# A change to a kernel

A Trainium2 kernel in Tile. Each change is traced through the code before it is run; then its result is given, and at the end why.

## The inputs

From the reference program:

~~~python
D_MODEL = 1024
BATCH = 1
SEQ = 512
DEPTH = 2
HEAD_DIM = 64
HG_HEADS = 4
HG_WIDTH = HG_HEADS * HEAD_DIM
HG_CHUNK = 64
ATT_HEADS = 8
ATT_KV_HEADS = 2
ATT_WIDTH = ATT_HEADS * HEAD_DIM
ATT_KV_WIDTH = ATT_KV_HEADS * HEAD_DIM
WINDOW = 128
ROPE_THETA = 10000.0
SG_GROUPS = 4
SG_WIDTH = SG_GROUPS * HEAD_DIM
SG_CHUNK = 128
MIX_WIDTH = HG_WIDTH + ATT_WIDTH + SG_WIDTH
IN_SPLITS = (HG_WIDTH, HG_WIDTH, HG_WIDTH, HG_WIDTH,
             ATT_WIDTH, ATT_KV_WIDTH, ATT_KV_WIDTH,
             SG_WIDTH, SG_WIDTH)
IN_WIDTH = sum(IN_SPLITS)
D_FF = 2816
PLE_DIM = 256
N_NORMS = 8
EPS = 1e-6
MASK_VALUE = -1e30
LB_FLOOR = 1e-30
kernel_name = "hybrid_hgrn2_swa_sink_sgu_macaron"
_drawn_inputs = setup_inputs
def setup_inputs(seed: int = 0) -> dict:
    key = jax.random.key(seed)
    ks = jax.random.split(key, 20)
    def nrm(k, shape, scale):
        return jax.random.normal(k, shape, jnp.float32) * scale
    x = nrm(ks[0], (BATCH, SEQ, D_MODEL), 1.0)
    p = nrm(ks[1], (DEPTH, BATCH, SEQ, PLE_DIM), 1.0)
    positions = (jnp.arange(SEQ, dtype=jnp.int32)[None, :]
                 + jax.random.randint(ks[2], (BATCH, 1), 0, 1024, dtype=jnp.int32))
    return {
        "x": x,
        "p": p,
        "positions": positions,
        "norm_gains": 1.0 + nrm(ks[3], (DEPTH, N_NORMS, D_MODEL), 0.05),
        "w_in": nrm(ks[4], (DEPTH, D_MODEL, IN_WIDTH), D_MODEL ** -0.5),
        "w_out": nrm(ks[5], (DEPTH, MIX_WIDTH, D_MODEL), MIX_WIDTH ** -0.5),
        "ffn1_gate_up": nrm(ks[6], (DEPTH, D_MODEL, 2 * D_FF), D_MODEL ** -0.5),
        "ffn1_down": nrm(ks[7], (DEPTH, D_FF, D_MODEL), D_FF ** -0.5),
        "ffn2_gate_up": nrm(ks[8], (DEPTH, D_MODEL, 2 * D_FF), D_MODEL ** -0.5),
        "ffn2_down": nrm(ks[9], (DEPTH, D_FF, D_MODEL), D_FF ** -0.5),
        "hgrn_lb_logits": nrm(ks[10], (DEPTH, HG_WIDTH), 0.5),
        "hgrn_norm_gain": 1.0 + nrm(ks[11], (DEPTH, HEAD_DIM), 0.05),
        "attn_sinks": nrm(ks[12], (DEPTH, ATT_HEADS), 0.5),
        "sg_ln_gain": 1.0 + nrm(ks[13], (DEPTH, SG_WIDTH), 0.05),
        "sg_spatial_w": nrm(ks[14], (DEPTH, SG_GROUPS, SG_CHUNK, SG_CHUNK), SG_CHUNK ** -0.5),
        "sg_spatial_b": 1.0 + nrm(ks[15], (DEPTH, SG_GROUPS, SG_CHUNK), 0.1),
        "ple_proj": nrm(ks[16], (DEPTH, PLE_DIM, D_MODEL), PLE_DIM ** -0.5),
        "ple_gate": nrm(ks[17], (DEPTH, D_MODEL, D_MODEL), D_MODEL ** -0.5),
    }
def setup_inputs(seed=0):
    import zlib
    import numpy as np
    out = dict(_drawn_inputs(seed))
    spreads = {}
    factors = {'attn_sinks': 7.766, 'sg_ln_gain': 3.297, 'hgrn_norm_gain': 3.585}
    for name, (base, spread) in spreads.items():
        noise = np.random.default_rng([zlib.crc32(name.encode()), seed]).standard_normal(out[name].shape)
        drawn = base * np.exp(spread * noise) if base else spread * noise
        out[name] = __import__('jax').numpy.asarray(drawn.astype(out[name].dtype))
    for name, factor in factors.items():
        out[name] = (out[name] * factor).astype(out[name].dtype)
    return out
~~~

## The kernel

This version passes the check below.

~~~python
import math
from contextlib import ExitStack
import numpy as np
import concourse.bass as bass
import concourse.tile as tile
from concourse import mybir
from concourse._compat import with_exitstack
F32 = mybir.dt.float32
F32R = mybir.dt.float32r
I32 = mybir.dt.int32
U8 = mybir.dt.uint8
BF16 = mybir.dt.bfloat16
AF = mybir.ActivationFunctionType
ALU = mybir.AluOpType
AX = mybir.AxisListType
PSUM = bass.MemoryType.PSUM
P = 128
D = 1024
S = 512
NT = S // P
KD = D // P
DFF = 2816
KF = DFF // P
EPS = 1e-6
NLEV = 7
TINY = 1e-30
CUT = 2.0 ** -60
ALL = slice(None)
def shape_constants():
    c = {}
    c["c_ident"] = np.eye(P, dtype=np.float32)
    rot = np.zeros((P, P), np.float32)
    for b in range(0, P, 64):
        for d in range(32):
            rot[b + d + 32, b + d] = -1.0
            rot[b + d, b + d + 32] = 1.0
    c["c_rot"] = rot
    inv = (np.float64(10000.0) ** (-(np.arange(32, dtype=np.float32)) / np.float32(32)).astype(np.float64)).astype(np.float32)
    c["c_inv"] = np.tile(inv, 4).reshape(P, 1)
    spans = np.zeros((P, 8, P), np.float32)
    lmask = np.zeros((P, NLEV, 64), np.float32)
    tt = np.arange(P)
    for lv in range(NLEV):
        s = 64 >> lv
        for t in range(P):
            mid = t // (2 * s) * 2 * s + s
            if t >= mid:
                spans[mid:t + 1, lv, t] = 1.0
            else:
                spans[t + 1:mid, lv, t] = 1.0
        second = tt[(tt // s) % 2 == 1]
        for i, t in enumerate(second):
            base = t // (2 * s) * 2 * s
            lmask[base:base + s, lv, i] = 1
    spans[:, 7, :] = (tt[:, None] <= tt[None, :])
    c["c_spans"] = spans.reshape(P, 8 * P)
    c["c_lmask"] = lmask.reshape(P, NLEV * 64)
    band = np.full((P, 2 * P), -1e30, np.float32)
    for q in range(P):
        band[q, q + 1:q + P + 1] = 0.0
    c["c_band"] = band
    c["c_triu"] = np.triu(np.ones((P, P), np.float32))
    hm = np.zeros((P, 2), np.float32)
    hm[:64, 0] = 1.0
    hm[64:, 1] = 1.0
    c["c_hm"] = hm
    return c
@with_exitstack
def kernel_body(ctx: ExitStack, tc: tile.TileContext, a: dict, out: bass.AP, phases=None):
    nc = tc.nc
    seq = phases or [(l, f) for l in range(2) for f in ("ffn1", "mix", "ffn2", "ple")]
    const = ctx.enter_context(tc.tile_pool(name="const", bufs=1))
    hpool = ctx.enter_context(tc.tile_pool(name="hpool", bufs=1))
    hT_pool = ctx.enter_context(tc.tile_pool(name="hT", bufs=4))
    wpool = ctx.enter_context(tc.tile_pool(name="w", bufs=5))
    small = ctx.enter_context(tc.tile_pool(name="small", bufs=8))
    psum = ctx.enter_context(tc.tile_pool(name="psum", bufs=2, space=PSUM))
    bpool = ctx.enter_context(tc.tile_pool(name="boundary", bufs=1))
    upool = ctx.enter_context(tc.tile_pool(name="tiles", bufs=1))
    U_BUFS = {"l": 25, "o": 4, "t": 9, "r": 5}
    def ctile(name, shape, dt=F32, bufs=1):
        return const.tile(shape, dt, tag=name, name=name, bufs=bufs)
    PS_BUFS = {"pg": 2, "pm": 4, "pt": 2}
    def ps(name, tag):
        return psum.tile([P, 512], F32, tag=tag, name=name, bufs=PS_BUFS[tag])
    def ut(name, tag, dt=F32):
        return upool.tile([P, 512], dt, tag=tag, name=name, bufs=U_BUFS[tag])
    def bt(name):
        return ut(name, "r")
    def sm(name, w=1, tag="n"):
        return small.tile([P, 8], F32, tag="sm" + tag, name=name)[:, :w]
    def load_const(name, src, shape=None, dt=F32):
        t = ctile(name, shape or list(src.shape), dt)
        nc.sync.dma_start(t[:], src)
        return t
    ident = load_const("ident", a["c_ident"])
    h = []
    for t in range(NT):
        ht = hpool.tile([P, D], F32, tag=f"h{t}", name=f"h{t}")
        nc.sync.dma_start(ht[:], a["x"][0, t * P:(t + 1) * P, :])
        h.append(ht)
    mhalf = ctile("mhalf", [P, 8])
    nc.vector.memset(mhalf[:], -0.5)
    WST = 2
    lo_turn = [0]
    LOMOD = 1000
    def split_lo(out_, in_, hi):
        lo_turn[0] += 1
        eng = nc.gpsimd if lo_turn[0] % LOMOD == 1 else nc.vector
        eng.tensor_tensor(out=out_, in0=in_, in1=hi.bitcast(F32), op=ALU.subtract)
    def load_w(view, k=None, utag=None):
        st = wpool.tile([P, 1024], F32, tag="wst", name="wst", bufs=WST)
        nc.sync.dma_start(st[:].rearrange("p (a b) -> p a b", a=k) if k else st[:], view)
        if utag:
            his = [ut("uwh", utag, F32R) for _ in range(2)]
            los = [ut("uwl", utag, F32R) for _ in range(2)]
            for n in range(2):
                nc.scalar.copy(his[n][:], st[:, n * 512:(n + 1) * 512])
                split_lo(los[n][:], st[:, n * 512:(n + 1) * 512], his[n][:])
            return lambda c, w=512: (his[c // 512][:, c % 512:c % 512 + w], los[c // 512][:, c % 512:c % 512 + w])
        hi = wpool.tile([P, 1024], F32R, tag="whi", name="whi")
        lo = wpool.tile([P, 1024], F32R, tag="wlo", name="wlo")
        nc.scalar.copy(hi[:], st[:])
        split_lo(lo[:], st[:], hi[:])
        return lambda c, w=512: (hi[:, c:c + w], lo[:, c:c + w])
    def pow_mhalf(v, w=1, tag="n"):
        r = sm("r", w, tag)
        nc.gpsimd.tensor_tensor(out=r, in0=v, in1=mhalf[:, :w], op=ALU.pow)
        return r
    HN = [slice(0, 512), slice(512, 1024)]
    def load_gain(l, i):
        g = []
        for n in range(2):
            g.append(bpool.tile([P, 512], F32, tag="gain", name=f"gain{l}{i}{n}", bufs=4))
            nc.sync.dma_start(g[n][:], a["norm_gains"][l, i:i + 1, HN[n]].to_broadcast([P, 512]))
        return g
    def post_tile(t, parts, g, scale):
        sums = sm("ssq", 2)
        tmp = [bt("tmp") for _ in range(2)]
        v = sm("v")
        for n in range(2):
            nc.scalar.activation(tmp[n][:], parts[n], AF.Square, accum_out=sums[:, n:n + 1])
            if n:
                nc.vector.tensor_scalar(out=v, in0=sums[:, 0:1], scalar1=sums[:, 1:2], scalar2=D * EPS, op0=ALU.add, op1=ALU.add)
            nc.vector.scalar_tensor_tensor(out=tmp[n][:], in0=parts[n], scalar=scale, in1=g[n][:],
                                           op0=ALU.mult, op1=ALU.mult)
        r = pow_mhalf(v)
        for n in range(2):
            nc.vector.scalar_tensor_tensor(out=h[t][:, HN[n]], in0=tmp[n][:], scalar=r, in1=h[t][:, HN[n]],
                                     op0=ALU.mult, op1=ALU.add)
    def new_hT(name):
        his = [hT_pool.tile([P, 4, S], F32R, tag="hT", name=f"{name}h{i}") for i in range(2)]
        los = [hT_pool.tile([P, 4, S], F32R, tag="hT", name=f"{name}l{i}") for i in range(2)]
        return his, los
    def pre_tile(t, g, hT):
        his, los = hT
        ss = sm("ss", 2)
        hn = [bt("hn") for _ in range(2)]
        for n in range(2):
            nc.scalar.activation(hn[n][:], h[t][:, HN[n]], AF.Square, accum_out=ss[:, n:n + 1])
        v = sm("v")
        nc.vector.tensor_scalar(out=v, in0=ss[:, 0:1], scalar1=ss[:, 1:2], scalar2=D * EPS, op0=ALU.add, op1=ALU.add)
        r = pow_mhalf(v)
        for n in range(2):
            nc.vector.scalar_tensor_tensor(out=hn[n][:], in0=h[t][:, HN[n]], scalar=r, in1=g[n][:], op0=ALU.mult, op1=ALU.mult)
        for q in range(2):
            pt = ps("ptr", "pt")
            for j in range(4):
                nc.tensor.transpose(pt[:, j * P:(j + 1) * P], hn[q][:, j * P:(j + 1) * P], ident[:])
            p3 = pt[:].rearrange("p (j s) -> p j s", j=4)
            hi = his[q][:, :, t * P:(t + 1) * P]
            nc.scalar.copy(hi, p3)
            nc.vector.tensor_tensor(out=los[q][:, :, t * P:(t + 1) * P], in0=p3, in1=hi.bitcast(F32), op=ALU.subtract)
    def split_ps(pt, name, tag):
        hi, lo = ut(name + "h", tag, F32R), ut(name + "l", tag, F32R)
        nc.scalar.copy(hi[:], pt)
        nc.vector.tensor_tensor(out=lo[:], in0=pt, in1=hi[:].bitcast(F32), op=ALU.subtract)
        return hi, lo
    def mm3(acc, lhs, rhs, first, last):
        (lh, ll), (rh, rl) = lhs, rhs
        nc.tensor.matmul(acc, lh, rh, start=first, stop=False)
        nc.tensor.matmul(acc, lh, rl, start=False, stop=False)
        nc.tensor.matmul(acc, ll, rh, start=False, stop=last)
    def cut(pair, sl):
        return pair[0][:, sl], pair[1][:, sl]
    def hT_k(hT, k, tok):
        return hT[0][k // 4][:, k % 4, tok], hT[1][k // 4][:, k % 4, tok]
    def tsl(t):
        return slice(t * P, (t + 1) * P)
    TAIL = 3
    chains = []
    HALVES = [slice(0, 256), slice(256, 512)]
    def ffn(l, w_gu, w_down, i, ends, hook):
        def load_gu(mp):
            w = {}
            for q in range(2):
                for gu in range(2):
                    c0 = gu * DFF + mp * 256
                    w[gu, q] = load_w(w_gu[q * 512:(q + 1) * 512, c0:c0 + 256].rearrange("(k p) c -> p k c", p=P), 4)
            return w
        w = load_gu(0)
        yield
        hT = hTs[i]
        gT = [None] * KF
        for mp in range(KF // 2):
            parts = HALVES if mp == 0 else [slice(0, 512)]
            tags = [("pg", "pm"), ("pm", "pt")][mp % 2]
            acc = {(m, gu): ps(f"gu{m}{gu}", tags[m]) for m in range(2) for gu in range(2)}
            for tok in parts:
                for m in range(2):
                    for gu in range(2):
                        for k in range(KD):
                            mm3(acc[m, gu][:, tok], w[gu, k // 4]((k % 4) * 256 + m * P, P),
                                hT_k(hT, k, tok), k == 0, k == KD - 1)
                    if tok.stop == 512:
                        gT[mp * 2 + m] = ut("g", "l")
                        sg = ut("sg", "r")
                        nc.scalar.activation(sg[:], acc[m, 0][:], AF.Silu)
                        nc.vector.tensor_tensor(out=gT[mp * 2 + m][:], in0=acc[m, 1][:], in1=sg[:], op=ALU.mult)
            if mp + 1 < KF // 2:
                w = load_gu(mp + 1)
        hook()
        gpost, npre = ends()
        ORD = {0: "pt", 1: "pg", 2: "pm", 3: "pm"}
        accs = {(t, n): ps(f"acc{t}{n}", ORD[t]) for t in range(NT) for n in range(2)}
        ws, gs = {}, {}
        for k in range(KF):
            ws[k] = load_w(w_down[k * P:(k + 1) * P, :])
            gh, gl = ut("gh", "t", F32R), ut("gl", "t", F32R)
            nc.scalar.copy(gh[:], gT[k][:])
            nc.vector.tensor_tensor(out=gl[:], in0=gT[k][:], in1=gh[:].bitcast(F32), op=ALU.subtract)
            gs[k] = gh, gl
            if k < KF - TAIL:
                for t in range(NT):
                    for n in range(2):
                        mm3(accs[t, n][:], cut(gs[k], tsl(t)), ws[k](n * 512), k == 0, False)
        for t in range(NT):
            tail = [(n, k) for n in range(2) for k in range(KF - TAIL, KF)]
            for n, k in (sorted(tail, key=lambda x: x[1]) if t == NT - 1 else tail):
                mm3(accs[t, n][:], cut(gs[k], tsl(t)), ws[k](n * 512), False, k == KF - 1)
        for t in range(NT):
            chains.append((t, [accs[t, n][:] for n in range(2)], gpost, 16.0, npre))
    def ple(l, i, ends):
        wp = [load_w(a["ple_proj"][l, k * P:(k + 1) * P, :], utag="l") for k in range(2)]
        raw = [ut("praw", "r") for _ in range(2)]
        for j in range(2):
            nc.sync.dma_start(raw[j][:].rearrange("p (t c) -> p t c", t=2),
                              a["p"][l, 0, j * 256:(j + 1) * 256, :].rearrange("(t p) c -> p t c", p=P))
        pT = []
        for k in range(2):
            pt = ps("ppT", "pm")
            for t in range(NT):
                nc.tensor.transpose(pt[:, tsl(t)], raw[t // 2][:, (t % 2) * 256 + k * P:(t % 2) * 256 + (k + 1) * P], ident[:])
            pT.append(split_ps(pt[:], "pT", "t"))
        wg = [load_w(a["ple_gate"][l, k * P:(k + 1) * P, :], utag="l" if k < 3 else None) for k in range(KD)]
        yield
        hT = hTs[i]
        gpost, npre = ends()
        for t in range(NT):
            pj = [ps("pj", "pm") for n in range(2)]
            gt = [ps("gate", "pg") for n in range(2)]
            for n in range(2):
                for k in range(2):
                    mm3(pj[n][:], cut(pT[k], tsl(t)), wp[k](n * 512), k == 0, k == 1)
            ks = list(range(KD)) if t < NT - 1 else [3, 4, 5, 6, 7, 0, 1, 2]
            steps = [(n, k) for n in range(2) for k in ks]
            if t == NT - 1:
                steps = [(n, k) for k in ks[:5] for n in range(2)] + [(n, k) for n in range(2) for k in ks[5:]]
            for n, k in steps:
                mm3(gt[n][:], hT_k(hT, k, tsl(t)), wg[k](n * 512), k == ks[0], k == ks[-1])
            ys = []
            for n in range(2):
                y = ut("y", "t")
                nc.scalar.activation(y[:], gt[n][:], AF.Sigmoid)
                nc.vector.tensor_tensor(out=y[:], in0=pj[n][:], in1=y[:], op=ALU.mult)
                ys.append(y[:])
            if t < NT - 1:
                post_tile(t, ys, gpost, 32.0)
                npre(t)
        chains.append((NT - 1, ys, gpost, 32.0, npre))
    mixers = any(f == "mix" for _, f in seq)
    C = {}
    def mix_setup():
        for n in ("rot", "hm", "band", "inv"):
            C[n] = load_const(n, a["c_" + n])
        C["lmask"] = ctile("lmask", [P, NLEV * 64], U8)
        lm = ut("lmst", "r")
        nc.sync.dma_start(lm[:, :NLEV * 64], a["c_lmask"])
        nc.vector.tensor_copy(C["lmask"][:], lm[:, :NLEV * 64])
        C["spans"] = ctile("spans", [P, 8 * P], F32R)
        for i in range(2):
            st = ut("spst", "r")
            nc.sync.dma_start(st[:], a["c_spans"][:, i * 512:(i + 1) * 512])
            nc.vector.tensor_copy(C["spans"][:, i * 512:(i + 1) * 512], st[:])
        lb = ctile("lb", [P, 8, 4])
        lg = ctile("lg", [P, 4])
        nc.sync.dma_start(lg[:].rearrange("p (l c) -> p l c", l=2), a["hgrn_lb_logits"].rearrange("l (c p) -> p l c", p=P))
        mx, e, sm_, pr = ctile("lbm", [P, 2]), ctile("lbe", [P, 4]), ctile("lbs", [P, 2]), ctile("lbp", [P, 4])
        nc.vector.tensor_tensor(out=mx[:], in0=lg[:, 0:2], in1=lg[:, 2:4], op=ALU.max)
        for l in range(2):
            nc.vector.tensor_tensor(out=e[:, 2 * l:2 * l + 2], in0=lg[:, 2 * l:2 * l + 2], in1=mx[:], op=ALU.subtract)
        pl = nc.scalar.preload_act_table_set("natural_log_exp_and_others")
        with tc.issue_after(tc.keep_in_program_order(pl).ins):
            nc.scalar.activation(e[:], e[:], AF.Exp)
            nc.vector.tensor_tensor(out=sm_[:], in0=e[:, 0:2], in1=e[:, 2:4], op=ALU.add)
            nc.vector.reciprocal(sm_[:], sm_[:])
            for l in range(2):
                nc.vector.tensor_tensor(out=pr[:, 2 * l:2 * l + 2], in0=e[:, 2 * l:2 * l + 2], in1=sm_[:], op=ALU.mult)
            LB, A_, CC, CA, KD_, OM, T0, T1 = (lb[:, i, :] for i in range(8))
            nc.vector.tensor_tensor(out=LB[:, 0:2], in0=pr[:, 0:2], in1=pr[:, 0:2], op=ALU.subtract)
            nc.vector.tensor_tensor(out=LB[:, 2:4], in0=pr[:, 0:2], in1=pr[:, 2:4], op=ALU.add)
            nc.vector.tensor_tensor(out=LB[:, 2:4], in0=LB[:, 2:4], in1=pr[:, 0:2], op=ALU.subtract)
            nc.vector.tensor_scalar(out=T0, in0=LB, scalar1=TINY, scalar2=None, op0=ALU.max)
            nc.vector.tensor_tensor(out=KD_, in0=T0, in1=LB, op=ALU.subtract)
            nc.vector.tensor_scalar(out=T1, in0=T0, scalar1=1.0 / CUT, scalar2=1.0, op0=ALU.mult, op1=ALU.min)
            nc.vector.tensor_scalar(out=T0, in0=T0, scalar1=CUT, scalar2=None, op0=ALU.max)
            nc.scalar.activation(T0, T0, AF.Ln)
            nc.scalar.activation(T1, T1, AF.Ln)
            nc.vector.tensor_tensor(out=A_, in0=T0, in1=T1, op=ALU.add)
            nc.vector.tensor_scalar(out=OM, in0=LB, scalar1=-1.0, scalar2=1.0, op0=ALU.mult, op1=ALU.add)
            nc.vector.tensor_scalar(out=CC, in0=OM, scalar1=CUT, scalar2=None, op0=ALU.max)
            nc.scalar.activation(CC, CC, AF.Ln)
            nc.vector.tensor_tensor(out=CA, in0=CC, in1=A_, op=ALU.subtract)
        C["lb"] = dict(A=A_, c=CC, cA=CA, kd=KD_, om=OM)
        pi = ut("pi", "r", I32)
        nc.sync.dma_start(pi[:], a["positions"].to_broadcast([P, S]))
        ang = ut("ang", "r")
        nc.vector.tensor_copy(ang[:], pi[:])
        nc.vector.tensor_scalar(out=ang[:], in0=ang[:], scalar1=C["inv"][:, 0:1], scalar2=None, op0=ALU.mult)
        C1 = 6.28125
        r1 = 2 * math.pi - C1
        C2 = math.floor(r1 * 2 ** 18) / 2 ** 18
        r2 = r1 - C2
        C3 = math.floor(r2 * 2 ** 28) / 2 ** 28
        C4 = float(np.float32(r2 - C3))
        MAGIC = 1.5 * 2 ** 23
        for nm, turn, off in (("sin", 0.0, 0.0), ("cos", 0.25, math.pi / 2)):
            tb = ctile(nm, [P, S])
            n_ = ut("nturn", "r")
            nc.vector.tensor_scalar(out=n_[:], in0=ang[:], scalar1=float(np.float32(1 / (2 * math.pi))), scalar2=turn, op0=ALU.mult, op1=ALU.add)
            nc.vector.tensor_scalar(out=n_[:], in0=n_[:], scalar1=MAGIC, scalar2=None, op0=ALU.add)
            nc.vector.tensor_scalar(out=n_[:], in0=n_[:], scalar1=MAGIC, scalar2=None, op0=ALU.subtract)
            src = ang
            for cst in (C1, C2, C3, C4):
                nc.vector.scalar_tensor_tensor(out=tb[:], in0=n_[:], scalar=-cst, in1=src[:], op0=ALU.mult, op1=ALU.add)
                src = tb
            if off:
                nc.vector.tensor_scalar(out=tb[:], in0=tb[:], scalar1=float(np.float32(off)), scalar2=None, op0=ALU.add)
            nc.vector.tensor_scalar(out=tb[:], in0=tb[:], scalar1=3.1415925, scalar2=-3.1415925, op0=ALU.min, op1=ALU.max)
            C[nm] = tb
        for nm in ("sin", "cos"):
            nc.scalar.activation(C[nm][:], C[nm][:], AF.Sin)
        C["S"] = [[ctile(f"S{c}{i}", [P, P]) for i in range(2)] for c in range(2)]
        for c in range(2):
            for i in range(2):
                nc.gpsimd.memset(C["S"][c][i][:], 0.0)
    def mix_params(l):
        d = {}
        d["sink"] = ctile("sink", [P, 8], bufs=2)
        nc.sync.dma_start(d["sink"][:], a["attn_sinks"][l:l + 1, :].to_broadcast([P, 8]))
        d["hgain"] = ctile("hgain", [P, 64], bufs=2)
        nc.sync.dma_start(d["hgain"][:], a["hgrn_norm_gain"][l:l + 1, :].to_broadcast([P, 64]))
        d["lng"] = ctile("lng", [P, 256])
        nc.sync.dma_start(d["lng"][:], a["sg_ln_gain"][l:l + 1, :].to_broadcast([P, 256]))
        d["sgb"] = ctile("sgb", [P, 4], bufs=2)
        nc.sync.dma_start(d["sgb"][:], a["sg_spatial_b"][l].rearrange("g t -> t g"))
        raw = ut("sgw", "r")
        nc.sync.dma_start(raw[:].rearrange("p (g s) -> p g s", g=4), a["sg_spatial_w"][l].rearrange("g t s -> t g s"))
        triu = ut("triu", "r")
        nc.sync.dma_start(triu[:, :P], a["c_triu"])
        pt = ps("wT", "pt")
        for g in range(4):
            nc.tensor.transpose(pt[:, tsl(g)], raw[:, tsl(g)], ident[:])
        d["wT"] = ctile("wT", [P, 512])
        nc.vector.tensor_tensor(out=d["wT"][:].rearrange("p (g s) -> p g s", g=4), in0=pt[:].rearrange("p (g s) -> p g s", g=4),
                                in1=triu[:, :P].unsqueeze(1).to_broadcast([P, 4, P]), op=ALU.mult)
        return d
    def mix(l, i, ends, prms):
        yield from mix_body(l, i, ends, prms)
    def mix_body(l, i_, ends, prms):
        W = a["w_in"][l]
        tt, stt, ts_ = nc.vector.tensor_tensor, nc.vector.scalar_tensor_tensor, nc.vector.tensor_scalar
        act = nc.scalar.activation
        def rows_cols(c0, in_l=0):
            return [load_w(W[j * 256:(j + 1) * 256, c0:c0 + 512].rearrange("(k p) c -> p k c", p=P), 2,
                           "l" if j < in_l else None) for j in range(4)]
        def cols(c0):
            return [load_w(W[q * 512:(q + 1) * 512, c0:c0 + 256].rearrange("(k p) c -> p k c", p=P), 4) for q in range(2)]
        def tok_gemm(w, t, name):
            acc = ps(name, "pg")
            for k in range(KD):
                mm3(acc[:], hT_k(hT, k, tsl(t)), w[k // 2]((k % 2) * 512), k == 0, k == KD - 1)
            return acc
        def chan_gemm(w, m, name):
            acc = ps(name, "pg")
            for k in range(KD):
                mm3(acc[:], w[k // 4]((k % 4) * 256 + m * P, P), hT_k(hT, k, ALL), k == 0, k == KD - 1)
            return acc
        w = rows_cols(1792, 2)
        yield
        hT = hTs[i_]
        prm = prms[i_]
        ug = []
        for t in range(NT):
            acc = tok_gemm(w, t, "sg")
            u = ut("ug", "l")
            act(u[:], acc[:], AF.Gelu_apprx_tanh)
            st6, mv = sm("bn6", 6, "s"), sm("mv", 3, "s")
            nc.vector.bn_stats(st6, u[:, 256:])
            nc.vector.bn_aggr(mv[:, 0:2], st6)
            ts_(out=mv[:, 2:3], in0=mv[:, 1:2], scalar1=EPS, scalar2=None, op0=ALU.add)
            r = pow_mhalf(mv[:, 2:3], tag="s")
            ts_(out=u[:, 256:], in0=u[:, 256:], scalar1=mv[:, 0:1], scalar2=r, op0=ALU.subtract, op1=ALU.mult)
            nc.gpsimd.tensor_tensor(out=u[:, 256:], in0=u[:, 256:], in1=prm["lng"][:], op=ALU.mult)
            ug.append(u)
        pl = tc.keep_in_program_order(nc.scalar.preload_act_table_set("natural_log_exp_and_others"))
        def lact(*args, **kw):
            with tc.issue_after(pl.ins):
                act(*args, **kw)
        lbp = {k_: v_[:, 2 * l:2 * l + 2] for k_, v_ in C["lb"].items()}
        w = cols(256)
        kk, lfT = [], []
        for c in range(2):
            z = chan_gemm(w, c, "zf")
            sc = {k_: v_[:, c:c + 1] for k_, v_ in lbp.items()}
            L, ls, kx, M = ut("L", "t"), ut("ls", "t"), ut("kx", "l"), ut("M", "t")
            lact(L[:], z[:], AF.Abs)
            lact(L[:], L[:], AF.Exp, scale=-1.0)
            lact(L[:], L[:], AF.Ln, bias=1.0)
            stt(out=ls[:], in0=z[:], scalar=0.0, in1=L[:], op0=ALU.min, op1=ALU.subtract)
            stt(out=kx[:], in0=z[:], scalar=0.0, in1=L[:], op0=ALU.max, op1=ALU.add)
            lact(kx[:], kx[:], AF.Exp, scale=-1.0)
            ts_(out=kx[:], in0=kx[:], scalar1=sc["om"], scalar2=sc["kd"], op0=ALU.mult, op1=ALU.subtract)
            kk.append(kx)
            lact(L[:], ls[:], AF.Abs, bias=sc["cA"])
            lact(L[:], L[:], AF.Exp, scale=-1.0)
            lact(L[:], L[:], AF.Ln, bias=1.0)
            ts_(out=M[:], in0=ls[:], scalar1=sc["c"], scalar2=sc["A"], op0=ALU.add, op1=ALU.max)
            nc.vector.tensor_tensor(out=M[:], in0=M[:], in1=L[:], op=ALU.add)
            pt = ps("lfT", "pt")
            for n in range(NT):
                nc.tensor.transpose(pt[:, tsl(n)], M[:, tsl(n)], ident[:])
            lfT.append(split_ps(pt[:], "lfT", "l"))
        w = cols(0)
        qp = []
        dg = []
        for c in range(2):
            z = chan_gemm(w, c, "zq")
            pads = [ut("qp", "l") for _ in range(2)]
            for i in range(2):
                for g in range(2):
                    act(pads[i][:, g * 256:(g + 1) * 256], z[:, i * 256:(i + 1) * 256], AF.Copy, scale=C["hm"][:, g:g + 1])
            qp.append(pads)
            prod = ut("qk", "t")
            tt(out=prod[:], in0=z[:], in1=kk[c][:], op=ALU.mult)
            psd = ps("dg", "pt")
            for n in range(NT):
                nc.tensor.matmul(psd[:, n * 2:n * 2 + 2], prod[:, tsl(n)], C["hm"][:], start=True, stop=True)
            d_ = sm("dgc", 8, "d")
            nc.vector.tensor_copy(d_, psd[:, 0:8])
            dg.append(d_)
        w = rows_cols(512)
        vt, gt = [ut("vt", "l") for _ in range(2)], [ut("gt", "l") for _ in range(2)]
        for t in range(NT):
            acc = tok_gemm(w, t, "ig")
            half = slice((t % 2) * 256, (t % 2) * 256 + 256)
            nc.scalar.copy(vt[t // 2][:, half], acc[:, :256])
            nc.scalar.copy(gt[t // 2][:, half], acc[:, 256:])
        for i in range(2):
            g, e = gt[i], ut("ge", "t")
            lact(e[:], g[:], AF.Abs)
            lact(e[:], e[:], AF.Exp, scale=-1.0)
            lact(e[:], e[:], AF.Ln, bias=1.0)
            stt(out=e[:], in0=g[:], scalar=0.0, in1=e[:], op0=ALU.min, op1=ALU.subtract)
            lact(e[:], e[:], AF.Exp)
            nc.gpsimd.tensor_tensor(out=g[:].rearrange("p (a d) -> p a d", d=64), in0=e[:].rearrange("p (a d) -> p a d", d=64),
                                    in1=prm["hgain"][:].unsqueeze(1).to_broadcast([P, 8, 64]), op=ALU.mult)
        def vtok(n):
            return vt[n // 2][:, (n % 2) * 256:(n % 2) * 256 + 256]
        oT = [dict() for _ in range(NT)]
        def sgu(n):
            pm = ps("sgm", "pt")
            for g in range(4):
                nc.tensor.matmul(pm[:, g * 64:(g + 1) * 64], prm["wT"][:, tsl(g)], ug[n][:, 256 + g * 64:256 + (g + 1) * 64], start=True, stop=True)
            for g in range(4):
                gs = slice(g * 64, (g + 1) * 64)
                stt(out=ug[n][:, gs], in0=pm[:, gs], scalar=prm["sgb"][:, g:g + 1], in1=ug[n][:, gs], op0=ALU.add, op1=ALU.mult)
        def sg_out(i):
            pt = ps("sgT", "pt")
            for j in range(4):
                nc.tensor.transpose(pt[:, tsl(j)], ug[2 * i + j // 2][:, tsl(j % 2)], ident[:])
            o = split_ps(pt[:], "osg", "l")
            for j in range(4):
                oT[2 * i + j // 2][6 + j % 2] = cut(o, tsl(j))
        ogs = {}
        KENG = [nc.gpsimd, nc.gpsimd]
        def hgrn(n):
            po = ps("ho", "pm")
            aT = ut("aT", "t")
            for c in range(2):
                E = []
                mis = ut("mis", "t")
                qb, sfx, ks, kT = (mis[:, tsl(j)] for j in range(4))
                for i in range(2):
                    pe = ps("pe", "pm")
                    sp = C["spans"][:, i * 512:(i + 1) * 512]
                    nc.tensor.matmul(pe[:], lfT[c][0][:, tsl(n)], sp, start=True, stop=False)
                    nc.tensor.matmul(pe[:], lfT[c][1][:, tsl(n)], sp, start=False, stop=True)
                    e = ut("E", "t")
                    lact(e[:], pe[:], AF.Exp)
                    E.append(e)
                    if i == 1 and n < NT - 1:
                        tot = sm("tot", 1, "h")
                        nc.vector.tensor_copy(tot, pe[:, 511:512])
                        lact(sfx, pe[:, 384:], AF.Exp, scale=-1.0, bias=tot)
                for g in range(2):
                    hp, q0 = slice(g * 64, (g + 1) * 64), g * 256 + (n % 2) * P
                    tt(out=qb[hp, :], in0=qp[c][n // 2][hp, q0:q0 + P], in1=E[1][hp, 384:], op=ALU.mult)
                if n < NT - 1:
                    nc.gpsimd.tensor_tensor(out=ks, in0=kk[c][:, tsl(n)], in1=sfx, op=ALU.mult)
                at = aT[:, c * 256:(c + 1) * 256].rearrange("p (g i) -> p g i", g=2)
                tt(out=at, in0=ident[:].unsqueeze(1).to_broadcast([P, 2, P]),
                   in1=dg[c][:, 2 * n:2 * n + 2].unsqueeze(2).to_broadcast([P, 2, P]), op=ALU.mult)
                for i in range(2):
                    nl = 4 if i == 0 else 3
                    K = ut("Kl", "t")
                    KENG[i].tensor_tensor(out=K[:, :nl * P].rearrange("p (l t) -> p l t", l=nl), in0=E[i][:, :nl * P].rearrange("p (l t) -> p l t", l=nl),
                                            in1=kk[c][:, tsl(n)].unsqueeze(1).to_broadcast([P, nl, P]), op=ALU.mult)
                    Q = ut("Ql", "t")
                    pa = ps("pa", "pm")
                    for j in range(nl):
                        lv = i * 4 + j
                        s = 64 >> lv
                        qv = qp[c][n // 2][:].rearrange("p (g t) -> p g t", g=2)[:, :, (n % 2) * P:(n % 2 + 1) * P]
                        qv = qv.rearrange("p g (b h s) -> p g b h s", h=2, s=s)[:, :, :, 1, :]
                        ev = E[i][:, tsl(j)].rearrange("p (b h s) -> p b h s", h=2, s=s)[:, :, 1, :]
                        nb = 64 // s
                        tt(out=Q[:, tsl(j)].rearrange("p (g b s) -> p g b s", g=2, s=s), in0=qv,
                           in1=ev.unsqueeze(1).to_broadcast([P, 2, nb, s]), op=ALU.mult)
                        nc.tensor.matmul(pa[:, tsl(j)], K[:, tsl(j)], Q[:, tsl(j)], start=True, stop=True)
                    for j in range(nl):
                        lv = i * 4 + j
                        s = 64 >> lv
                        nb = 64 // s
                        dst = at.rearrange("p g (b h s) -> p g b h s", h=2, s=s)[:, :, :, 1, :]
                        mk = C["lmask"][:, lv * 64:(lv + 1) * 64].rearrange("p (b s) -> p b s", s=s).unsqueeze(1).to_broadcast([P, 2, nb, s])
                        nc.vector.copy_predicated(dst, mk, pa[:, tsl(j)].rearrange("p (g b s) -> p g b s", g=2, s=s))
                cs = slice(c * P, (c + 1) * P)
                if n:
                    nc.tensor.matmul(po[:, cs], qb, C["S"][c][n % 2][:], start=True, stop=False)
                for g in range(2):
                    hs = slice(c * P + g * 64, c * P + g * 64 + 64)
                    nc.tensor.matmul(po[:, hs], at[:, g, :], vtok(n)[:, hs], start=not n, stop=g == 1 or not n)
                if n < NT - 1:
                    pk = ps("pk", "pm")
                    nc.tensor.transpose(pk[:, :P], ks, ident[:])
                    nc.scalar.copy(kT, pk[:, :P])
                    nc.tensor.matmul(pk[:, P:256], kT, vtok(n)[:, cs], start=True, stop=True)
                    Sn = C["S"][c][(n + 1) % 2]
                    for g in range(2):
                        hp = slice(g * 64, (g + 1) * 64)
                        if n == 0:
                            nc.vector.tensor_copy(Sn[hp, hp], pk[hp, P + g * 64:P + g * 64 + 64])
                        else:
                            stt(out=Sn[hp, hp], in0=C["S"][c][n % 2][hp, hp], scalar=E[1][hp, 511:512],
                                in1=pk[hp, P + g * 64:P + g * 64 + 64], op0=ALU.mult, op1=ALU.add)
            if n % 2 == 0:
                ogs[n // 2] = ut("og", "t")
            og = ogs[n // 2][:, (n % 2) * 256:(n % 2) * 256 + 256]
            act(og, po[:, :256], AF.Square)
            s4 = sm("s4", 4, "h")
            nc.vector.tensor_reduce(out=s4, in_=og.rearrange("p (a d) -> p a d", d=64), axis=AX.X, op=ALU.add)
            ts_(out=s4, in0=s4, scalar1=1.0 / 64, scalar2=EPS, op0=ALU.mult, op1=ALU.add)
            r = pow_mhalf(s4, 4, "h")
            tt(out=og.rearrange("p (a d) -> p a d", d=64), in0=po[:, :256].rearrange("p (a d) -> p a d", d=64),
               in1=r.unsqueeze(2).to_broadcast([P, 4, 64]), op=ALU.mult)
            nc.vector.tensor_tensor(out=og, in0=og, in1=gt[n // 2][:, (n % 2) * 256:(n % 2) * 256 + 256], op=ALU.mult)
        def hg_out(i):
            pt = ps("hgT", "pt")
            for j in range(4):
                nc.tensor.transpose(pt[:, tsl(j)], ogs[i][:, tsl(j)], ident[:])
            o = split_ps(pt[:], "ohg", "o")
            for j in range(4):
                oT[2 * i + j // 2][j % 2] = cut(o, tsl(j))
        for n in range(NT):
            sgu(n)
            if n % 2:
                sg_out(n // 2)
        for n in range(NT):
            hgrn(n)
            if n % 2:
                hg_out(n // 2)
        def rope(acc, outs):
            raw, t1 = ut("raw", "r"), ut("t1", "r")
            nc.scalar.copy(raw[:], acc[:])
            pr = ps("rot", "pg")
            nc.tensor.matmul(pr[:], C["rot"][:], raw[:], start=True, stop=True)
            nc.gpsimd.tensor_tensor(out=t1[:], in0=raw[:], in1=C["cos"][:], op=ALU.mult)
            tt(out=raw[:], in0=pr[:], in1=C["sin"][:], op=ALU.mult)
            for rows, dst in outs:
                tt(out=dst[rows, :], in0=raw[rows, :], in1=t1[rows, :], op=ALU.add)
        w = cols(1536)
        R0, R1 = slice(0, 64), slice(64, 128)
        kd = [ut("kd", "l") for _ in range(2)]
        rope(chan_gemm(w, 0, "zk"), [(R0, kd[0]), (R1, kd[1])])
        nc.scalar.copy(kd[0][R1, :], kd[0][R0, :])
        nc.scalar.copy(kd[1][R0, :], kd[1][R1, :])
        av = ut("avT", "r")
        nc.scalar.copy(av[:], chan_gemm(w, 1, "zv")[:])
        pt = ps("avp", "pg")
        for n in range(NT):
            nc.tensor.transpose(pt[:, tsl(n)], av[:, tsl(n)], ident[:])
        va = ut("va", "l")
        nc.scalar.copy(va[:], pt[:])
        qr = []
        for i in range(2):
            w = cols(1024 + i * 256)
            for m in range(2):
                q = ut("qr", "l")
                rope(chan_gemm(w, m, "zaq"), [(ALL, q)])
                qr.append(q)
        def attention(n):
            nk = 2 if n else 1
            k0 = max(n - 1, 0) * P
            Pm = {}
            mx, nm, den, sk = (sm(x, 8, "a") for x in ("mx", "nm", "den", "sk"))
            for g in range(2):
                for p_ in range(2):
                    pr = slice(p_ * 64, p_ * 64 + 64)
                    sc = ps("sc", "pm")
                    pm = ut("Pm", "t")
                    Pm[g, p_] = pm
                    for jj in range(2):
                        nc.tensor.matmul(sc[:, jj * 256:jj * 256 + nk * P], qr[2 * g + jj][pr, tsl(n)], kd[g][pr, k0:k0 + nk * P], start=True, stop=True)
                    for jj in range(2):
                        hd = 4 * g + 2 * jj + p_
                        nc.vector.tensor_tensor_reduce(out=pm[:, jj * 256:jj * 256 + nk * P], in0=sc[:, jj * 256:jj * 256 + nk * P],
                                                       in1=C["band"][:, 256 - nk * P:], scale=0.125, scalar=prm["sink"][:, hd:hd + 1],
                                                       op0=ALU.add, op1=ALU.max, accum_out=mx[:, hd:hd + 1])
                        ts_(out=nm[:, hd:hd + 1], in0=mx[:, hd:hd + 1], scalar1=-1.0, scalar2=None, op0=ALU.mult)
                        lact(pm[:, jj * 256:jj * 256 + nk * P], pm[:, jj * 256:jj * 256 + nk * P], AF.Exp, bias=nm[:, hd:hd + 1], accum_out=den[:, hd:hd + 1])
            tt(out=sk, in0=prm["sink"][:], in1=mx, op=ALU.subtract)
            lact(sk, sk, AF.Exp)
            tt(out=den, in0=den, in1=sk, op=ALU.add)
            nc.vector.reciprocal(den, den)
            po = ps("ao", "pm")
            for g in range(2):
                PT = []
                for p_ in range(2):
                    for jj in range(2):
                        hd = 4 * g + 2 * jj + p_
                        nc.vector.tensor_scalar(out=Pm[g, p_][:, jj * 256:jj * 256 + nk * P], in0=Pm[g, p_][:, jj * 256:jj * 256 + nk * P],
                                                scalar1=den[:, hd:hd + 1], scalar2=None, op0=ALU.mult)
                for kb in range(nk):
                    pt = ps("pT", "pm")
                    for p_ in range(2):
                        for jj in range(2):
                            nc.tensor.transpose(pt[:, tsl(2 * p_ + jj)], Pm[g, p_][:, jj * 256 + kb * P:jj * 256 + (kb + 1) * P], ident[:])
                    pts = ut("PT", "t")
                    if kb:
                        nc.vector.tensor_copy(pts[:], pt[:])
                    else:
                        nc.scalar.copy(pts[:], pt[:])
                    PT.append(pts)
                for kb in range(nk):
                    for p_ in range(2):
                        nc.tensor.matmul(po[p_ * 64:(p_ + 1) * 64, g * 256:(g + 1) * 256], va[:, k0 + kb * P + g * 64:k0 + kb * P + (g + 1) * 64],
                                         PT[kb][:, p_ * 256:(p_ + 1) * 256], start=kb == 0, stop=kb == nk - 1)
            ats = split_ps(po[:], "oat", "t")
            for j in range(4):
                oT[n][2 + j] = cut(ats, tsl(j))
        attention(0)
        gpost, npre = ends()
        ks = [6, 7, 3, 4, 5, 0, 1, 2]
        wo = {k: load_w(a["w_out"][l, k * P:(k + 1) * P, :], utag="l" if k < 3 else None) for k in ks}
        def out_gemm(t):
            acc = [ps("wo", "pg") for n in range(2)]
            steps = [(n, k) for n in range(2) for k in ks]
            if t == NT - 1:
                steps = [(n, k) for k in ks[:5] for n in range(2)] + [(n, k) for n in range(2) for k in ks[5:]]
            for n, k in steps:
                mm3(acc[n][:], oT[t][k], wo[k](n * 512), k == ks[0], k == ks[-1])
            return [x[:] for x in acc]
        for n in range(1, NT):
            attention(n)
            post_tile(n - 1, out_gemm(n - 1), gpost, 32.0)
            npre(n - 1)
        chains.append((NT - 1, out_gemm(NT - 1), gpost, 32.0, npre))
    PRE = {"ffn1": 0, "mix": 2, "ffn2": 4, "ple": 6}
    hTs = {}
    def make_pre(i):
        if i >= len(seq):
            def fin(t):
                nc.sync.dma_start(out[0, t * P:(t + 1) * P, :], h[t][:])
            return fin
        l, f = seq[i]
        g = load_gain(l, PRE[f])
        for n in range(2):
            nc.gpsimd.tensor_scalar(out=g[n][:], in0=g[n][:], scalar1=32.0, scalar2=None, op0=ALU.mult)
        hTs[i] = new_hT(f"hT{i}")
        return lambda t: pre_tile(t, g, hTs[i])
    def maker(i):
        def ends():
            l, f = seq[i]
            return load_gain(l, PRE[f] + 1), make_pre(i + 1)
        return ends
    prms = {}
    state = {"setup": not mixers}
    def hook_for(i):
        def hook():
            if i + 1 < len(seq) and seq[i + 1][1] == "mix":
                if not state["setup"]:
                    mix_setup()
                    state["setup"] = True
                prms[i + 1] = mix_params(seq[i + 1][0])
        return hook
    def phase(i):
        l, f = seq[i]
        if f == "mix":
            return mix(l, i, maker(i), prms)
        if f == "ple":
            return ple(l, i, maker(i))
        return ffn(l, a[f + "_gate_up"][l], a[f + "_down"][l], i, maker(i), hook_for(i))
    def drain(gen):
        for _ in gen:
            pass
    if seq[0][1] == "mix":
        hook_for(-1)()
    pre = make_pre(0)
    run = phase(0)
    next(run)
    for t in range(NT):
        pre(t)
    for i in range(len(seq)):
        drain(run)
        todo = list(chains)
        chains.clear()
        if i + 1 < len(seq):
            run = phase(i + 1)
            next(run)
        for t, parts, g, scale, npre in todo:
            post_tile(t, parts, g, scale)
            npre(t)
_INS = ["x", "p", "positions", "norm_gains", "w_in", "w_out", "ffn1_gate_up", "ffn1_down", "ffn2_gate_up", "ffn2_down",
        "hgrn_lb_logits", "hgrn_norm_gain", "attn_sinks", "sg_ln_gain", "sg_spatial_w", "sg_spatial_b", "ple_proj", "ple_gate"]
def kernel(**inputs):
    import concourse.bacc as _bacc
    from concourse.bass_utils import run_bass_kernel_spmd as _run
    nc = _bacc.Bacc("TRN2", target_bir_lowering=False, num_devices=1)
    arrays, aps = {}, {}
    named = {n: np.ascontiguousarray(inputs[n]) for n in _INS}
    named.update(shape_constants())
    for name, arr in named.items():
        arrays[f"in_{name}_dram"] = arr
        aps[name] = nc.dram_tensor(f"in_{name}_dram", arr.shape, mybir.dt.from_np(arr.dtype), kind="ExternalInput").ap()
    o = nc.dram_tensor("out_0_dram", (1, S, D), F32, kind="ExternalOutput").ap()
    with tile.TileContext(nc) as tc:
        kernel_body(tc, aps, o)
    r = _run(nc, [arrays], core_ids=[0])
    return r.results[0]["out_0_dram"]
~~~

## The check

Each version is built for the chip and then run in the instruction-level simulator with its race detector on. The run must end, and the outputs must be finite and agree with the reference within bounds. A version can fail by a data race, a semaphore race, a deadlock, NaN or inf, wrong values, a read of memory that it has not written, or a refusal by the build. The simulator fills memory that was never written with NaN and refuses most reads of bytes that still belong to an earlier tile. Tile gives a tile its slot at its first write; tiles of one tag take their slots in the order in which the code first writes them, while other ready work may be reordered; a deadlock over slots is found when the kernel is built.

## Change 1, to the kernel above

~~~diff
--- before.py
+++ after.py
@@ -102,13 +102,9 @@
     mhalf = ctile("mhalf", [P, 8])
     nc.vector.memset(mhalf[:], -0.5)
     WST = 2
-    lo_turn = [0]
-    LOMOD = 1000
-    def split_lo(out_, in_, hi):
-        lo_turn[0] += 1
-        eng = nc.gpsimd if lo_turn[0] % LOMOD == 1 else nc.vector
+    def split_lo(out_, in_, hi, eng=nc.vector):
         eng.tensor_tensor(out=out_, in0=in_, in1=hi.bitcast(F32), op=ALU.subtract)
-    def load_w(view, k=None, utag=None):
+    def load_w(view, k=None, utag=None, eng=nc.vector):
         st = wpool.tile([P, 1024], F32, tag="wst", name="wst", bufs=WST)
         nc.sync.dma_start(st[:].rearrange("p (a b) -> p a b", a=k) if k else st[:], view)
         if utag:
@@ -116,12 +112,12 @@
             los = [ut("uwl", utag, F32R) for _ in range(2)]
             for n in range(2):
                 nc.scalar.copy(his[n][:], st[:, n * 512:(n + 1) * 512])
-                split_lo(los[n][:], st[:, n * 512:(n + 1) * 512], his[n][:])
+                split_lo(los[n][:], st[:, n * 512:(n + 1) * 512], his[n][:], eng)
             return lambda c, w=512: (his[c // 512][:, c % 512:c % 512 + w], los[c // 512][:, c % 512:c % 512 + w])
         hi = wpool.tile([P, 1024], F32R, tag="whi", name="whi")
         lo = wpool.tile([P, 1024], F32R, tag="wlo", name="wlo")
         nc.scalar.copy(hi[:], st[:])
-        split_lo(lo[:], st[:], hi[:])
+        split_lo(lo[:], st[:], hi[:], eng)
         return lambda c, w=512: (hi[:, c:c + w], lo[:, c:c + w])
     def pow_mhalf(v, w=1, tag="n"):
         r = sm("r", w, tag)
@@ -493,7 +489,7 @@
             for j in range(4):
                 oT[2 * i + j // 2][6 + j % 2] = cut(o, tsl(j))
         ogs = {}
-        KENG = [nc.gpsimd, nc.gpsimd]
+        KENG = [nc.vector, nc.gpsimd]
         def hgrn(n):
             po = ps("ho", "pm")
             aT = ut("aT", "t")
@@ -516,11 +512,9 @@
                 for g in range(2):
                     hp, q0 = slice(g * 64, (g + 1) * 64), g * 256 + (n % 2) * P
                     tt(out=qb[hp, :], in0=qp[c][n // 2][hp, q0:q0 + P], in1=E[1][hp, 384:], op=ALU.mult)
-                if n < NT - 1:
-                    nc.gpsimd.tensor_tensor(out=ks, in0=kk[c][:, tsl(n)], in1=sfx, op=ALU.mult)
                 at = aT[:, c * 256:(c + 1) * 256].rearrange("p (g i) -> p g i", g=2)
-                tt(out=at, in0=ident[:].unsqueeze(1).to_broadcast([P, 2, P]),
-                   in1=dg[c][:, 2 * n:2 * n + 2].unsqueeze(2).to_broadcast([P, 2, P]), op=ALU.mult)
+                for g in range(2):
+                    act(at[:, g, :], ident[:], AF.Copy, scale=dg[c][:, 2 * n + g:2 * n + g + 1])
                 for i in range(2):
                     nl = 4 if i == 0 else 3
                     K = ut("Kl", "t")
@@ -545,6 +539,8 @@
                         dst = at.rearrange("p g (b h s) -> p g b h s", h=2, s=s)[:, :, :, 1, :]
                         mk = C["lmask"][:, lv * 64:(lv + 1) * 64].rearrange("p (b s) -> p b s", s=s).unsqueeze(1).to_broadcast([P, 2, nb, s])
                         nc.vector.copy_predicated(dst, mk, pa[:, tsl(j)].rearrange("p (g b s) -> p g b s", g=2, s=s))
+                if n < NT - 1:
+                    nc.gpsimd.tensor_tensor(out=ks, in0=kk[c][:, tsl(n)], in1=sfx, op=ALU.mult)
                 cs = slice(c * P, (c + 1) * P)
                 if n:
                     nc.tensor.matmul(po[:, cs], qb, C["S"][c][n % 2][:], start=True, stop=False)
@@ -588,8 +584,6 @@
                 sg_out(n // 2)
         for n in range(NT):
             hgrn(n)
-            if n % 2:
-                hg_out(n // 2)
         def rope(acc, outs):
             raw, t1 = ut("raw", "r"), ut("t1", "r")
             nc.scalar.copy(raw[:], acc[:])
@@ -619,6 +613,7 @@
                 q = ut("qr", "l")
                 rope(chan_gemm(w, m, "zaq"), [(ALL, q)])
                 qr.append(q)
+        hg_out(0)
         def attention(n):
             nk = 2 if n else 1
             k0 = max(n - 1, 0) * P
@@ -670,9 +665,10 @@
             for j in range(4):
                 oT[n][2 + j] = cut(ats, tsl(j))
         attention(0)
+        hg_out(1)
         gpost, npre = ends()
-        ks = [6, 7, 3, 4, 5, 0, 1, 2]
-        wo = {k: load_w(a["w_out"][l, k * P:(k + 1) * P, :], utag="l" if k < 3 else None) for k in ks}
+        ks = [6, 7, 0, 1, 5, 2, 3, 4]
+        wo = {k: load_w(a["w_out"][l, k * P:(k + 1) * P, :], utag="l" if k in ks[5:] else None) for k in ks}
         def out_gemm(t):
             acc = [ps("wo", "pg") for n in range(2)]
             steps = [(n, k) for n in range(2) for k in ks]
~~~

### Trace

1. Hunks in order.
- `split_lo`/`load_w` lose the counter and gain `eng=nc.vector`. No caller of `load_w` passes `eng`.
- `KENG[0]` becomes `nc.vector`, for the write of `K` (tag "t") at i=0.
- The `ks` product (a slice of `mis`, tag "t") moves below the level loop.
- `at` is written by two ScalarE `Copy` activations with a pointer scale from `dg[c]`, in place of one `tt`.
- `hg_out(0)` moves after the `qr` loop and `hg_out(1)` after `attention(0)`. This touches `ogs` (tag "t"), PSUM tag "pt" and tag "o".
- `ks` is reordered. Tag "l" now holds w_out blocks 2, 3, 4, and `whi`/`wlo` hold 6, 7, 0, 1, 5.

2. `split_lo`. `lo_turn[0] % 1000 == 1` held on the first call, and at most again at call 1001. Those subtractions move from GpSimd to VectorE, the engine that the default `eng=nc.vector` binds. All operands are in SBUF and start at partition 0. The result is the same.

3. `KENG[0]`. In0 is `E[0][:, :512]` viewed [P,4,128], in1 is `kk[c][:, tsl(n)]` broadcast to [P,4,128], and the output is `K[:, :512]`. Both inputs are fp32 in SBUF from partition 0, so they start in the same quadrant and the two-input hang condition is not met. `E` is written by `lact(e[:], pe[:], AF.Exp)` earlier in program order.

4. `at`. The old value was `at[p,g,i] = ident[p,i] * dg[c][p,2n+g]`. The new line computes `Copy(scale*ident)` with scale `dg[c][:, 2n+g]`, the same product. For n=0 the columns are 0,1; for n=3 they are 6,7, inside the 8 that `nc.vector.tensor_copy(d_, psd[:, 0:8])` writes.
- `at[:, g, :]` is the contiguous range `aT[:, c*256+g*128 : +128]`, so both g cover all 256 columns before `copy_predicated` overlays them.
- The Trainium skill, "ScalarE: Activation LUTs", allows a per-partition pointer as scale and lists copy in every table set, so no table switch falls between the neighbouring `lact` Exp calls.
- `aT` is now first written by ScalarE rather than VectorE. The order of first writes in the code is still `E0`, `E1`, `mis` (through `sfx`, or `qb` at n=3), `aT`.

5. Moved `ks`. It reads `sfx`, written under the same `n < NT - 1` guard. It is read by `nc.tensor.transpose(pk[:, :P], ks, ident[:])`, which still comes after it. Nothing in between writes `mis[:, tsl(1)]` or `mis[:, tsl(2)]`.

6. Does keeping `ogs` alive overflow tag "t" (9 slots) in `hgrn`? A tile is live from its first write to its last use.
- hgrn(2), c=1: `ogs[0]` is now live, with `aT`, `E0`, `E1`, `mis`: 5. `K0`, `Q0` make 7, and both are freed by the `pa` matmuls, which need no later "t" tile. `K1`, `Q1` make at most 9.
- End of hgrn(2): `ogs[1]` is first written by `act(og, po[:, :256], AF.Square)`, after `aT` has been read into `po`.
- hgrn(3), c=1: `ogs[0]`, `ogs[1]`, `aT`, `E0`, `E1`, `mis` make 6, and `K0`, `Q0` make 8. `E0` is done after i=0. `K1` takes the 9th slot, and `Q1` takes the slot of `E0`, freed by the level 0-3 products, whose inputs are all written earlier.
The forced peak is 8, one above the earlier 7, so the writes can proceed.

7. The k/v/q projection section allocates only tags "r", "l" and "pg", so the two `ogs` cost nothing there. `hg_out(0)` reads `ogs[0]`, fully written by hgrn(0) and hgrn(1). It takes a "pt" bank that `sg_out` released long before, and writes 2 "o" tiles.

8. Tag "t" in `attention(0)`, with `ogs[1]` live and nk=1.
- Four `Pm` plus `ogs[1]` make 5.
- g=0 adds one `PT` (6) and g=1 adds another (7).
- `ats` needs 2 more, which gives at most 9 even with nothing freed.
`hg_out(1)` then frees `ogs[1]`. Its outputs bring tag "o" to 4 of 4, and the readers are `out_gemm` 0..3. No fifth "o" tile is asked for until the next layer's mix.

9. `attention(1)` starts with `ats(0)` live (2), four `Pm` (6) and two `PT` for g=0 (8). The g=0 `Pm` are freed by their transposes and the g=0 `PT` by the matmuls into `po`, so the g=1 `PT` and `ats(1)` fit. If `hg_out(1)` lagged, `ogs[1]` would hold one slot, but it depends only on "pt" and "o" slots, which are free.

10. Is `oT[t][k]` defined when it is read? `out_gemm(0)` is traced after both `hg_out` calls. Keys 0,1 come from `hg_out`, keys 2..5 from `attention(t)` and keys 6,7 from `sg_out`. The new `ks = [6,7,0,1,5,2,3,4]` is a permutation of 0..7. `start` falls on k=6 and `stop` on k=4 for each `acc[n]`. For t=3, the steps are `ks[:5]` interleaved over n and then `ks[5:]` per n, so k=6 is first and k=4 last for each n. The two accumulators are separate "pg" tiles in separate banks, so neither `start` clears the other's bits.

11. `whi`/`wlo` have `bufs=5` and must all live through `out_gemm(3)`. The blocks not in `ks[5:]` are 6, 7, 0, 1, 5, which is exactly 5 slots each. The earlier holders, from `cols(1536)` and `cols(1024 + i*256)`, are released by the `chan_gemm` matmuls before attention.

12. Tag "l" (25 slots) at the w_out load.
- Live tiles: `osg` 4, `kd` 2, `va` 1, `qr` 4, and three `utag` loads at 4 tiles each, 12. The total is 23.
- `ug` was freed by `sg_out`, and `kk`, `lfT`, `qp`, `vt`, `gt` by hgrn(3). None of them waits on `hg_out`, which reads only `ogs` and `ident`.
- The next phase's `load_gu(0)` uses `whi`/`wlo` and gets slots as `out_gemm(3)` finishes `ks[:5]`, which are exactly those blocks. It is traced after `out_gemm(3)`.

13. Does the staging tag `wst` (2 slots) form a cycle? Each stage is released by its copy and subtraction, which need only the slots counted in steps 11 and 12. In load order 6, 7, 0, 1, 5, 2, 3, 4 every destination slot becomes free without any later instruction.

14. Weighing. All values match the earlier version up to summation order, no pool grows, and no semaphore is written by hand. The riskiest change is the longer life of `ogs[0]` and `ogs[1]` in tag "t". It is closed by `U_BUFS` `"t": 9` against the forced peak of 8 in hgrn(3), and by `hg_out(1)` standing before `attention(1)`. A smaller risk remains that the scheduler's ordering turns this one-slot margin into a slot deadlock at build. The forecast is a pass.

Verdict before the run: it passes the check (chance of passing: 80 in 100).

### Result

The version passed the check.

## Why change 1 passed

A near version deadlocked:

~~~text
DeadlockException: Deadlock detected!
Tile gain050_6434 (needed by I-6435, InstDMACopy from kernel.py::135) is waiting for a slot of tag 'gain' of pool 'boundary' (bufs=4); all of that tag's slots are held by gain030_4169, gain031_4171, gain040_4173, gain041_4175.
Tile whi_4209 (needed by I-4211, InstTensorCopy from kernel.py::123) is waiting for a slot of tag 'whi' (without tag= or offset=, a tile's tag is its name) of pool 'w' (bufs=4); all of that tag's slots are held by whi_4185, whi_4191, whi_4197, whi_4203.
Tile wo_4525 (needed by I-4527, InstMatmult from kernel.py::181) is waiting for a slot of tag 'pg' of pool 'psum' (bufs=2); all of that tag's slots are held by wo_4340, wo_4341.
[cut]
~~~

From that version to this one (the hunks that bear on the fault; 7 others are left out):

~~~diff
--- before.py
+++ after.py
@@ -73,5 +73,5 @@
     hpool = ctx.enter_context(tc.tile_pool(name="hpool", bufs=1))
     hT_pool = ctx.enter_context(tc.tile_pool(name="hT", bufs=4))
-    wpool = ctx.enter_context(tc.tile_pool(name="w", bufs=4))
+    wpool = ctx.enter_context(tc.tile_pool(name="w", bufs=5))
     small = ctx.enter_context(tc.tile_pool(name="small", bufs=8))
     psum = ctx.enter_context(tc.tile_pool(name="psum", bufs=2, space=PSUM))
@@ -671,7 +666,8 @@
                 oT[n][2 + j] = cut(ats, tsl(j))
         attention(0)
+        hg_out(1)
         gpost, npre = ends()
-        ks = [6, 7, 3, 4, 5, 0, 1, 2]
-        wo = {k: load_w(a["w_out"][l, k * P:(k + 1) * P, :], utag="l" if k < 3 else None) for k in ks}
+        ks = [6, 7, 0, 1, 5, 2, 3, 4]
+        wo = {k: load_w(a["w_out"][l, k * P:(k + 1) * P, :], utag="l" if k in ks[5:] else None) for k in ks}
         def out_gemm(t):
             acc = [ps("wo", "pg") for n in range(2)]
~~~

The rule comes from the check's statement and the message: tiles of one tag that must be live together need that many slots, or the build finds a deadlock.

The tightest place is the w_out load, because all eight blocks are read by every `out_gemm(t)` up to t=3. The new `utag="l" if k in ks[5:] else None` sends blocks 2, 3, 4 to tag "l" (23 of 25 slots). Blocks 6, 7, 0, 1, 5 stay in `whi`/`wlo`, five tiles each against `tc.tile_pool(name="w", bufs=5)`, with no slot spare.

The near version had `bufs=4`, while `k < 3` also left five blocks (6, 7, 3, 4, 5). Four `whi` tiles, `whi_4185` to `whi_4203`, held every slot and `whi_4209`, likely block 5, waited. `wo_4340` and `wo_4341`, likely `out_gemm(0)`, could not finish without it, so `wo_4525` got no "pg" slot. The four holders are released only by `out_gemm(3)`, which closes the cycle. The wait of `gain050_6434` is likely downstream. That deadlock was found at build, so no program reached a chip.

The later `hg_out` calls keep both `ogs` tiles alive in tag "t". The forced peak in `hgrn(3)` is 8 against `"t": 9`. The pass is a simulator result; the chip is not run.

The trace in hindsight. Step 11 decided it: five blocks against `bufs=5`, the count the near run broke. Steps 6 and 12 recount correctly (8 of 9 in "t", 23 of 25 in "l").

Step 7 is false in "allocates only tags "r", "l" and "pg"": `cols` calls `load_w`, which also takes `wst`, `whi` and `wlo`. Its conclusion stands, since no "t" tile is taken there.

Step 14 named tag "t", with one slot spare, as the riskiest change, which holds: `whi`/`wlo` have none spare, but they held five blocks against `bufs=5` before the change too. The result settles its open doubt: the build found no slot deadlock. No step rested on left-out lines.

To carry over. When a change reassigns which weight blocks go to which tag, or moves a tile's last reader later, count per tag the tiles that must be live at once up to their last use and compare the count with that tag's `bufs`.
